# A change to a kernel

A Trainium2 kernel in Tile. Each change is traced through the code before it is run; then its result is given, and at the end why.

## The inputs

From the reference program:

~~~python
D_MODEL = 1024
BATCH = 1
SEQ = 256
DEPTH = 2
GRID_W = 64
CTX_LEN = 256
MIX_WIDTH = 2 * D_MODEL
SSD_WIDTH = D_MODEL
SSD_HEAD_DIM = 64
SSD_HEADS = SSD_WIDTH // SSD_HEAD_DIM
SSD_GROUPS = 2
SSD_HPG = SSD_HEADS // SSD_GROUPS
SSD_STATE = 128
SSD_CHUNK = 128
CONV_K = 3
CONV_CH = SSD_WIDTH + 2 * SSD_GROUPS * SSD_STATE
GLA_HEADS = 4
GLA_V_WIDTH = MIX_WIDTH - SSD_WIDTH
GLA_K_WIDTH = GLA_V_WIDTH // 2
GLA_DK = GLA_K_WIDTH // GLA_HEADS
GLA_DV = GLA_V_WIDTH // GLA_HEADS
GLA_GATE_RANK = 16
GLA_GATE_NORM = 16.0
GLA_CHUNK = 64
D_FF = 4 * D_MODEL
EPS = 1e-6
IN_COLS = (2 * SSD_WIDTH + 2 * SSD_GROUPS * SSD_STATE + 2 * SSD_HEADS
           + 2 * GLA_K_WIDTH + 2 * GLA_V_WIDTH + 2 * GLA_GATE_RANK)
kernel_name = 'hybrid_ssd_gla_prefix_dit_block'
_drawn_inputs = setup_inputs
def setup_inputs(seed: int = 0) -> dict:
    key = jax.random.key(seed)
    ks = jax.random.split(key, 24)
    D = D_MODEL
    f32 = jnp.float32
    def nrm(k, shape, scale):
        return jax.random.normal(k, shape, f32) * scale
    dt0 = jnp.exp(jax.random.uniform(ks[10], (DEPTH, 2, SSD_HEADS), f32)
                  * (math.log(0.1) - math.log(0.001)) + math.log(0.001))
    return {
        'x': nrm(ks[0], (BATCH, SEQ, D), 1.0),
        'c': nrm(ks[1], (BATCH, D), 1.0),
        'ctx': nrm(ks[2], (BATCH, CTX_LEN, D), 1.0),
        'c_ctx': nrm(ks[3], (D,), 1.0),
        'w_ada': nrm(ks[4], (DEPTH, D, 6 * D), 0.5 * D ** -0.5),
        'b_ada': nrm(ks[5], (DEPTH, 6 * D), 0.02),
        'norm1_g': 1.0 + nrm(ks[6], (DEPTH, D), 0.02),
        'w_in': nrm(ks[7], (DEPTH, D, IN_COLS), D ** -0.5),
        'conv_w': nrm(ks[8], (DEPTH, CONV_K, CONV_K, CONV_CH), 1.0 / CONV_K),
        'conv_b': nrm(ks[9], (DEPTH, CONV_CH), 0.02),
        'dt_bias': dt0 + jnp.log(-jnp.expm1(-dt0)),
        'a_log': jnp.log(jax.random.uniform(ks[11], (DEPTH, 2, SSD_HEADS), f32, minval=1.0, maxval=16.0)),
        'd_skip': 1.0 + nrm(ks[12], (DEPTH, 2, SSD_HEADS), 0.02),
        'ssd_norm_g': 1.0 + nrm(ks[13], (DEPTH, SSD_WIDTH), 0.02),
        'gla_w2': nrm(ks[14], (DEPTH, 2, GLA_GATE_RANK, GLA_K_WIDTH), GLA_GATE_RANK ** -0.5),
        'gla_b2': nrm(ks[15], (DEPTH, 2, GLA_K_WIDTH), 0.02),
        'gla_norm_g': 1.0 + nrm(ks[16], (DEPTH, GLA_DV), 0.02),
        'w_out': nrm(ks[17], (DEPTH, MIX_WIDTH, D), MIX_WIDTH ** -0.5),
        'norm2_g': 1.0 + nrm(ks[18], (DEPTH, D), 0.02),
        'w_ff1': nrm(ks[19], (DEPTH, D, D_FF), D ** -0.5),
        'w_ff2': nrm(ks[20], (DEPTH, D_FF, D), D_FF ** -0.5),
        'final_norm_g': 1.0 + nrm(ks[21], (D,), 0.02),
    }
def setup_inputs(seed=0):
    import zlib
    import numpy as np
    out = dict(_drawn_inputs(seed))
    spreads = {}
    factors = {'norm1_g': 4.978,
     'conv_b': 26.261,
     'd_skip': 200.0,
     'ssd_norm_g': 52.018,
     'gla_b2': 8.0,
     'gla_norm_g': 26.95,
     'norm2_g': 12.348,
     'final_norm_g': 20.732}
    for name, (base, spread) in spreads.items():
        noise = np.random.default_rng([zlib.crc32(name.encode()), seed]).standard_normal(out[name].shape)
        drawn = base * np.exp(spread * noise) if base else spread * noise
        out[name] = __import__('jax').numpy.asarray(drawn.astype(out[name].dtype))
    for name, factor in factors.items():
        out[name] = (out[name] * factor).astype(out[name].dtype)
    return out
~~~

## The kernel

This version passes the check below. Parts that the changes do not touch are left out, as marked.

~~~python
from contextlib import ExitStack
import concourse.bass as bass
import concourse.tile as tile
from concourse import mybir
from concourse.masks import make_identity
from concourse._compat import with_exitstack
F32 = mybir.dt.float32
BF16 = mybir.dt.bfloat16
F32R = mybir.dt.float32r
I32 = mybir.dt.int32
AF = mybir.ActivationFunctionType
ALU = mybir.AluOpType
PSUM = bass.MemoryType.PSUM
P = 128
D = 1024
KD = D // P
T = 512
EPS = 1e-6
C_Z, C_X, C_B, C_C, C_DT, C_Q, C_K, C_V, C_R, C_GA = (
    0, 1024, 2048, 2304, 2560, 2592, 3104, 3616, 4640, 5664)
@with_exitstack
def hybrid_kernel(ctx, tc, x, c, ctx_in, c_ctx, w_ada, b_ada, norm1_g, w_in, conv_w, conv_b,
# ... lines 23 to 25 left out
    V, S, G, PE = nc.vector, nc.scalar, nc.gpsimd, nc.tensor
    cp = ctx.enter_context(tc.tile_pool(name="cp", bufs=1))
    wp = ctx.enter_context(tc.tile_pool(name="wp", bufs=3))
    acc = ctx.enter_context(tc.tile_pool(name="acc", bufs=4, space=PSUM))
    spp = ctx.enter_context(tc.tile_pool(name="spp", bufs=4, space=PSUM))
    AHEAD = 700
    uid = [0]
    pool = [None]
    def nm(s):
        uid[0] += 1
        return f"{s}{uid[0]}"
    def spt():
        return spp.tile([P, 512], F32, tag="sp", name=nm("sp"))
    def act_(o, i, f, **kw):
        return S.activation(o, i, f, **kw)
    ident = cp.tile([P, P], F32, name="ident")
    make_identity(nc, ident)
    ones = cp.tile([P, 1], F32, name="ones")
    V.memset(ones, 1.0)
    mle_i = cp.tile([P, P], I32, name="mle_i")
    mge_i = cp.tile([P, P], I32, name="mge_i")
    mle = cp.tile([P, P], F32, name="mle")
    mge = cp.tile([P, P], F32, name="mge")
    for t_, sgn in ((mle_i, 1), (mle, 1), (mge_i, -1), (mge, -1)):
        G.memset(t_, 1)
        G.affine_select(t_, t_, pattern=[[sgn, P]], compare_op=ALU.is_ge, fill=0.0, base=0,
                        channel_multiplier=-sgn)
    m128 = cp.tile([P, 513], BF16, name="m128")
    m64 = cp.tile([P, 513], BF16, name="m64")
    for t_, s_ in ((m128, 128), (m64, 64)):
        V.memset(t_, 1.0)
        V.memset(t_[:, 0:513:s_], 0.0)
    sel = cp.tile([P, 48], F32R, name="sel")
    V.tensor_tensor(sel, ident[:, 0:48], ident[:, 64:112], op=ALU.add)
    comb = cp.tile([P, 2], F32, name="comb")
# ... lines 61 to 63 left out
    hT = cp.tile([P, KD, T], F32, name="hT")
    mods = [cp.tile([P, 48, 2], F32, name=f"mod{l}") for l in range(2)]
    gc1 = [cp.tile([P, KD, 2], F32, name=f"gc1_{l}") for l in range(2)]
    gc2 = [cp.tile([P, KD, 2], F32, name=f"gc2_{l}") for l in range(2)]
    cs = cp.tile([P, KD, 32], F32, name="cs")
    dtb = [cp.tile([48, 1], F32, name=f"dtb{l}") for l in range(2)]
    acol = [cp.tile([48, 1], F32, name=f"acol{l}") for l in range(2)]
    dsk = [cp.tile([P, 16], F32, name=f"dsk{l}") for l in range(2)]
    pA = cp.tile([P, P], F32, name="pA")
    pB = [cp.tile([P, 108], F32, name=f"pB{l}") for l in range(2)]
    pD = cp.tile([P, 84], F32, name="pD")
    with tc.tile_pool(name="st", bufs=1) as st:
        rD = st.tile([84, P], F32, name="rD")
# ... lines 77 to 85 left out
        for i in range(4):
            xt = st.tile([P, D], F32, name=f"xr{i}")
# ... lines 88 to 90 left out
        rA = st.tile([P, P], F32, name="rA")
# ... lines 92 to 94 left out
        rB = [st.tile([108, P], F32, name=f"rB{l}") for l in range(2)]
        for l in range(2):
            ld(rB[l], conv_w[l].rearrange("a b (f p) -> (a b f) p", p=P))
        dr = st.tile([P, 2, 2, 16], F32, name="dr")
        ld(dr, d_skip.unsqueeze(0).to_broadcast([P, 2, 2, 16]))
        for l in range(2):
# ... lines 101 to 107 left out
            V.tensor_scalar_mul(acol[l], acol[l], -1.0)
        def cols(dst, rows, n):
            ps = spt()
            PE.transpose(ps[:, 0:n], rows[0:n], ident[0:n, 0:n])
            V.tensor_copy(dst, ps[:, 0:n])
# ... lines 113 to 124 left out
    def bada(l, f):
        return pA[:, l * 48 + f:l * 48 + f + 1]
    cb_col = lambda l, f: pD[:, 16 + l * 12 + f:17 + l * 12 + f]
    sn_col = lambda l, f: pD[:, 40 + l * 8 + f:41 + l * 8 + f]
    b2_col = lambda l, d, h: pD[:, 56 + (l * 2 + d) * 4 + h:57 + (l * 2 + d) * 4 + h]
    fin_col = lambda f: pD[:, 72 + f:73 + f]
    gn_col = lambda l, f: pD[:, 80 + l * 2 + f:81 + l * 2 + f]
    cw_col = lambda l, ky, kx, f: pB[l][:, (ky * 3 + kx) * 12 + f:(ky * 3 + kx) * 12 + f + 1]
    def wraw(src, nk, ncol):
        raw = wp.tile([P, nk, ncol], F32, tag="wraw", name=nm("wr"))
        nc.sync.dma_start(raw, src.rearrange("(k p) c -> p k c", p=P))
        return raw
    def wsplit(raw, nk, ncol):
        hi = wp.tile([P, nk, ncol], F32R, tag="whi", name=nm("wh"))
        lo = wp.tile([P, nk, ncol], F32R, tag="wlo", name=nm("wl"))
        act_(hi, raw, AF.Copy)
        V.tensor_tensor(lo, raw, hi.bitcast(F32), op=ALU.subtract)
        return hi, lo
    def wblock(src, nk, ncol):
        with tc.high_priority(offset=AHEAD):
            return wsplit(wraw(src, nk, ncol), nk, ncol)
    def mm3(ps, a, b, start, stop):
        PE.matmul(ps, lhsT=a[0], rhs=b[0], start=start, stop=False)
        PE.matmul(ps, lhsT=a[0], rhs=b[1], start=False, stop=False)
        PE.matmul(ps, lhsT=a[1], rhs=b[0], start=False, stop=stop)
    def ada(l, blocks, rb=1):
        for b in blocks:
            ps = spt()
            for half in range(8 // rb):
                raw = pool[0].tile([P, rb, 512], F32, tag="t" if rb == 1 else "wada", name=nm("wa"))
                nc.sync.dma_start(raw, w_ada[l, half * rb * P:(half + 1) * rb * P, b * 512:b * 512 + 512]
                                  .rearrange("(k p) c -> p k c", p=P))
                for kk in range(rb):
                    k = half * rb + kk
                    j = k % 4
                    PE.matmul(ps[32 * j:32 * j + 32, :], lhsT=cs[:, k, :], rhs=raw[:, kk, :],
                              start=k < 4, stop=k >= 4, tile_position=(0, 32 * j))
            part = pool[0].tile([P, 512], F32, tag="t", name=nm("ada"))
            act_(part, ps, AF.Copy)
            p2 = spt()
            for i in range(4):
                PE.matmul(p2[:, 2 * i:2 * i + 2], lhsT=part[:, i * P:(i + 1) * P], rhs=comb,
                          start=True, stop=True)
            V.tensor_tensor(mods[l][:, b * 4:b * 4 + 4, :],
                            p2[:, 0:8].rearrange("p (a b) -> p a b", b=2),
                            pA[:, l * 48 + b * 4:l * 48 + b * 4 + 4].unsqueeze(2).to_broadcast([P, 4, 2]),
                            op=ALU.add)
    def gains(l, which):
        gc = (gc1, gc2)[which][l]
        s0 = 8 + 24 * which
        g0 = 96 + 16 * which + 8 * l
        V.scalar_tensor_tensor(gc, mods[l][:, s0:s0 + 8, :], 1.0,
                               pA[:, g0:g0 + 8].unsqueeze(2).to_broadcast([P, KD, 2]),
                               op0=ALU.add, op1=ALU.mult)
        return gc
    def rsqrt(src, n, mean, eps=EPS):
        v = cp.tile([P, n], F32, tag=f"rsv{n}", name=nm("rsv"), bufs=3)
        y = cp.tile([P, n], F32, tag=f"rsy{n}", name=nm("rsy"), bufs=3)
        t_ = cp.tile([P, n], F32, tag=f"rst{n}", name=nm("rst"), bufs=3)
        V.tensor_scalar(v, src, mean, eps, op0=ALU.mult, op1=ALU.add)
        act_(t_, v, AF.Ln)
        act_(y, t_, AF.Exp, scale=-0.5)
        V.tensor_tensor(t_, y, y, op=ALU.mult)
        V.tensor_tensor(t_, t_, v, op=ALU.mult)
        V.tensor_scalar(t_, t_, -0.5, 1.5, op0=ALU.mult, op1=ALU.add)
        V.tensor_tensor(y, y, t_, op=ALU.mult)
        return y
    def rms_stats(t0):
        n = (T - t0) // P
        ss = spt()
        for f in range(KD):
            sq = pool[0].tile([P, T], F32, tag="t", name=nm("sq"))
            act_(sq[:, t0:T], hT[:, f, t0:T], AF.Square)
            for i in range(n):
                PE.matmul(ss[:, i:i + 1], lhsT=sq[:, t0 + i * P:t0 + (i + 1) * P], rhs=ones,
                          start=f == 0 and i == 0, stop=f == KD - 1 and i == n - 1)
        return rsqrt(ss[:, 0:n], n, 1.0 / D)
    def segs(t0):
        return [(0, 256, 1), (256, 512, 0)] if t0 == 0 else [(256, 512, 0)]
    def norm_u(l, which, t0):
        y = rms_stats(t0)
        n = (T - t0) // P
        gc = gains(l, which)
        bc = spt()
        for i in range(n):
            PE.matmul(bc[:, t0 + i * P:t0 + (i + 1) * P], lhsT=y[:, i:i + 1].to_broadcast([P, P]),
                      rhs=ident, start=True, stop=True)
        u = []
        for f in range(KD):
            uh = pool[0].tile([P, T], F32R, tag="t", name=nm("uh"))
            ul = pool[0].tile([P, T], F32R, tag="t", name=nm("ul"))
            t_ = pool[0].tile([P, T], F32, tag="t", name=nm("nt"))
            V.tensor_tensor(t_[:, t0:T], hT[:, f, t0:T], bc[:, t0:T], op=ALU.mult)
            for a, b, v in segs(t0):
                V.tensor_scalar(t_[:, a:b], t_[:, a:b], gc[:, f, v:v + 1],
                                mods[l][:, 24 * which + f, v:v + 1], op0=ALU.mult, op1=ALU.add)
            act_(uh[:, t0:T], t_[:, t0:T], AF.Copy)
            V.tensor_tensor(ul[:, t0:T], t_[:, t0:T], uh[:, t0:T].bitcast(F32), op=ALU.subtract)
            u.append((uh, ul))
        return u
    def usl(u, k, a, b):
        return (u[k][0][:, a:b], u[k][1][:, a:b])
    def wsl(w, k, a, b):
        return (w[0][:, k, a:b], w[1][:, k, a:b])
    def proj_fm(w, u, c0, n, t0, evac, nk=KD):
        ncol = 256 if n % 256 == 0 else 128
        bk = 1024 // ncol
        for b in range(n // ncol):
            cc = c0 + b * ncol
            ws = [wblock(w[i * bk * P:(i + 1) * bk * P, cc:cc + ncol], bk, ncol) for i in range(nk // bk)]
            for f in range(ncol // P):
                ps = acc.tile([P, T], F32, tag="acc", name=nm("acc"))
                for k in range(nk):
                    mm3(ps[:, t0:T], wsl(ws[k // bk], k % bk, f * P, (f + 1) * P), usl(u, k, t0, T),
                        k == 0, k == nk - 1)
                with tc.high_priority(offset=AHEAD):
                    evac(b * (ncol // P) + f, ps)
    def proj_fk(w, u, c0, t0, evac, f0=0):
        pss = [acc.tile([P, T], F32, tag="acc", name=nm("acc")) for _ in range(4)]
        for b in range(4):
            wb = wblock(w[b * 2 * P:(b + 1) * 2 * P, c0:c0 + 512], 2, 512)
            for kk in range(2):
                k = b * 2 + kk
                for f in range(4):
                    mm3(pss[f][:, t0:T], wsl(wb, kk, f * P, (f + 1) * P), usl(u, k, t0, T), k == 0, k == KD - 1)
        for f in range(4):
            with tc.high_priority(offset=AHEAD):
                evac(f0 + f, pss[f])
    def proj_tm(w, u, c0, t0, evac):
        tl = list(range(t0 // P, 4))
        pss = {i: acc.tile([P, T], F32, tag="acc", name=nm("acc")) for i in tl}
        for b in range(4):
            wb = wblock(w[b * 2 * P:(b + 1) * 2 * P, c0:c0 + 512], 2, 512)
            for i in tl:
                for kk in range(2):
                    k = b * 2 + kk
                    mm3(pss[i], usl(u, k, i * P, (i + 1) * P), wsl(wb, kk, 0, 512), k == 0, k == KD - 1)
        for i in tl:
            with tc.high_priority(offset=AHEAD):
                evac(i, pss[i])
    def small(l, u):
        wv = w_in[l].rearrange("(k p) c -> p k c", p=P)
        w2 = mp.tile([112, 512], F32, tag="w2", name=nm("w2"), bufs=1)
        ps = acc.tile([P, T], F32, tag="acc", name=nm("acc"))
        for b in range(2):
            raw = wp.tile([P, 4, 112], F32, tag="wraw", name=nm("wr"))
# ... lines 271 to 281 left out
        ga = mp.tile([112, T], F32, tag="ga", name=nm("ga"), bufs=1)
        act_(ga[64:112], ps[64:112], AF.Copy)
        sA = mp.tile([112, T], F32, tag="t", name=nm("sA"))
        sB = mp.tile([112, T], F32, tag="t", name=nm("sB"))
        t1 = mp.tile([48, T], F32, tag="t", name=nm("t1"))
        t2 = mp.tile([48, T], F32, tag="t", name=nm("t2"))
        ahl = mp.tile([112, T], F32R, tag="ahl", name=nm("ahl"), bufs=1)
# ... lines 289 to 292 left out
        act_(t2, t2, AF.Exp, scale=-1.0)
        act_(t2, t2, AF.Ln, bias=1.0)
        V.scalar_tensor_tensor(t1, t1, 0.0, t2, op0=ALU.max, op1=ALU.add)
# ... lines 296 to 311 left out
        for s_ in (sA, sB):
# ... lines 313 to 315 left out
            tm = mp.tile([P, 4, 112], F32, tag=f"tm{len(tms)}", name=nm("tm"), bufs=1)
            act_(tm, pt[:, 0:448].rearrange("p (i r) -> p i r", r=112), AF.Copy)
            tms.append(tm)
        naf = mp.tile([P, 4, 16], F32, tag="naf", name=nm("naf"), bufs=1)
        V.tensor_scalar_mul(naf, tms[0][:, :, 0:16], -1.0)
        decs = []
        for d in range(2):
            pd = spt()
            row = P - 1 if d == 0 else 0
            for i in range(4):
                PE.matmul(pd[:, i * 16:i * 16 + 16], lhsT=ident[:, row:row + 1].to_broadcast([P, P]),
                          rhs=tms[1][:, i, 32 * d:32 * d + 16], start=True, stop=True)
            dec = mp.tile([P, 4, 16], F32, tag=f"dec{d}", name=nm("dec"), bufs=1)
            V.tensor_copy(dec, pd[:, 0:64].rearrange("p (i r) -> p i r", r=16))
            decs.append(dec)
        return dict(ga=ga, w2=w2, ahl=ahl, tm1=tms[0], naf=naf, tm2=tms[1], dec=decs)
    def mt(n="t"):
        return mp.tile([P, T], F32, tag="t", name=nm(n))
    def conv(l, f, ps, t0, dst):
        a = mt("cv")
        act_(a[:, t0:T], ps[:, t0:T], AF.Identity, bias=cb_col(l, f), scale=cw_col(l, 1, 1, f))
        if t0 == 0:
            for kx, o0, i0 in ((0, 1, 0), (2, 0, 1)):
                V.scalar_tensor_tensor(a[:, o0:o0 + 255], ps[:, i0:i0 + 255], cw_col(l, 1, kx, f),
                                       a[:, o0:o0 + 255], op0=ALU.mult, op1=ALU.add)
        a3 = a[:, 256:512].rearrange("p (y x) -> p y x", x=64)
        p3 = ps[:, 256:512].rearrange("p (y x) -> p y x", x=64)
        for ky in range(3):
            for kx in range(3):
                if ky == 1 and kx == 1:
                    continue
                y0, y1 = max(0, 1 - ky), min(4, 5 - ky)
                x0, x1 = max(0, 1 - kx), min(64, 65 - kx)
                V.scalar_tensor_tensor(a3[:, y0:y1, x0:x1],
                                       p3[:, y0 + ky - 1:y1 + ky - 1, x0 + kx - 1:x1 + kx - 1],
                                       cw_col(l, ky, kx, f), a3[:, y0:y1, x0:x1],
                                       op0=ALU.mult, op1=ALU.add)
        act_(dst[:, t0:T], a[:, t0:T], AF.Silu)
    def bcast(ap, n):
        return ap.unsqueeze(2).to_broadcast([ap.shape[0], ap.shape[1], n])
    def to_tok(src, dst):
        ps = spt()
        for i in range(4):
            PE.transpose(ps[:, i * P:(i + 1) * P], src[:, i * P:(i + 1) * P], ident)
        act_(dst, ps.rearrange("p (i c) -> p i c", c=P), AF.Copy)
    def to_heads(slabs, tl, gcol):
        t0 = tl[0] * P
        ps = spt()
        for i in tl:
            PE.transpose(ps[:, i * P:(i + 1) * P], slabs(i), ident)
        hh = mp.tile([P, T], F32R, tag="t", name=nm("hh"))
        hl = mp.tile([P, T], F32R, tag="t", name=nm("hl"))
        act_(hh[:, t0:T], ps[:, t0:T], AF.Copy, scale=gcol)
        V.scalar_tensor_tensor(hl[:, t0:T], ps[:, t0:T], gcol, hh[:, t0:T].bitcast(F32),
                               op0=ALU.mult, op1=ALU.subtract)
        return hh, hl
    def ssd_in(l, g, u, t0, after=None):
        r = {}
        xt = mp.tile([P, 4, 512], F32, tag="A", bufs=NA, name=nm("xt"))
        r["x"] = xt
        def evX(f, ps):
            sx = mt("sx")
            conv(l, g * 4 + f, ps, 0, sx)
            to_tok(sx, xt[:, :, f * P:(f + 1) * P])
        if after is not None:
            proj_fk(w_in[l], u, C_X + g * 512, 0, evX)
            r["sm"] = after()
        else:
            proj_fm(w_in[l], u, C_X + g * 512, 512, 0, evX)
        r["B"] = mt("BT")
        r["C"] = mt("CT")
        bt = mt("Bt").rearrange("p (i c) -> p i c", c=P)
        r["Bt"] = bt
        def evB(f, ps):
            conv(l, 8 + g, ps, 0, r["B"])
            to_tok(r["B"], bt)
        proj_fm(w_in[l], u, C_B + g * P, P, 0, evB)
        proj_fm(w_in[l], u, C_C + g * P, P, t0, lambda f, ps: conv(l, 10 + g, ps, t0, r["C"]))
        zt = mp.tile([P, 4, 512], F32, tag="A", bufs=NA, name=nm("zt"))
        r["z"] = zt
        proj_tm(w_in[l], u, C_Z + g * 512, t0, lambda i, ps: act_(zt[:, i, :], ps, AF.Silu))
        return r
    def ssd_scan(l, g, r, sm, t0):
        tl = list(range(t0 // P, 4))
        n = len(tl)
        BT, CT, Bt, xt, zt = r["B"], r["C"], r["Bt"], r["x"], r["z"]
        tm1, tm2, dec, ahl, naf = sm["tm1"], sm["tm2"], sm["dec"], sm["ahl"], sm["naf"]
        x4 = xt.rearrange("p i (h q) -> p i h q", q=64)
        y = mp.tile([P, 4, 512], F32, tag="A", bufs=NA, name=nm("y"))
        H = {}
        for d, order in ((0, (0, 1, 2, 3)), (1, (1, 0, 3, 2))):
            prev = None
            hst = mp.tile([P, 3, 512], F32, tag="A", bufs=NA, name=nm("H"))
            for idx, i in enumerate(order):
                H[d, i] = prev
                if idx == 3:
                    break
                xw = mt("xw")
                V.tensor_tensor(xw.rearrange("p (h q) -> p h q", q=64), x4[:, i],
                                bcast(tm2[:, i, 64 + 32 * d + 8 * g:72 + 32 * d + 8 * g], 64), op=ALU.mult)
                ps = spt()
                PE.matmul(ps, lhsT=Bt[:, i, :], rhs=xw, start=True, stop=True)
                nh = hst[:, idx]
                if prev is None:
                    act_(nh, ps, AF.Copy)
                else:
                    V.tensor_tensor(nh.rearrange("p (h q) -> p h q", q=64),
                                    prev.rearrange("p (h q) -> p h q", q=64),
# ... lines 424 to 429 left out
        for i in tl:
            for d in range(2):
                if H[d, i] is None:
                    continue
                ps = spt()
                PE.matmul(ps, lhsT=CT[:, i * P:(i + 1) * P], rhs=H[d, i], start=True, stop=True)
                e = bcast(tm2[:, i, 32 * d + 8 * g:32 * d + 8 * g + 8], 64)
                t_ = mt("yo")
                V.tensor_tensor(t_.rearrange("p (h q) -> p h q", q=64),
                                ps.rearrange("p (h q) -> p h q", q=64), e, op=ALU.mult)
                V.tensor_tensor(y[:, i], y[:, i], t_, op=ALU.add)
        pc = spt()
        for i in tl:
            PE.matmul(pc[:, i * P:(i + 1) * P], lhsT=BT[:, i * P:(i + 1) * P], rhs=CT[:, i * P:(i + 1) * P],
                      start=True, stop=True)
        cbf, cbb = mt("cbf"), mt("cbb")
        def v3(t_):
            return t_[:, t0:T].rearrange("p (i t) -> p i t", t=P)
        for dst, m in ((cbf, mle), (cbb, mge)):
            V.tensor_tensor(v3(dst), v3(pc), m.unsqueeze(1).to_broadcast([P, n, P]), op=ALU.mult)
        for hp in range(4):
            py = spt()
            for hh in range(2):
                hg = g * 8 + hp * 2 + hh
                gm = mt("gm")
                w = mt("w")
                for d in range(2):
                    pa = spt()
                    rr = 32 * d + hg
                    PE.matmul(pa[:, t0:T], lhsT=sel[0:112, rr:rr + 1].to_broadcast([112, P]),
                              rhs=ahl[:, t0:T], start=True, stop=True)
                    if d == 0:
                        for i in tl:
                            sl = slice(i * P, (i + 1) * P)
                            act_(gm[:, sl], pa[:, sl], AF.Identity, bias=naf[:, i, hg:hg + 1])
                    else:
                        for i in tl:
                            sl = slice(i * P, (i + 1) * P)
                            V.scalar_tensor_tensor(gm[:, sl], pa[:, sl], tm1[:, i, rr:rr + 1], gm[:, sl],
                                                   op0=ALU.subtract, op1=ALU.min)
                act_(gm[:, t0:T], gm[:, t0:T], AF.Exp)
                for i in tl:
                    sl = slice(i * P, (i + 1) * P)
                    act_(w[:, sl], cbf[:, sl], AF.Copy, scale=tm1[:, i, 64 + hg:65 + hg])
                    V.scalar_tensor_tensor(w[:, sl], cbb[:, sl], tm1[:, i, 96 + hg:97 + hg], w[:, sl],
                                           op0=ALU.mult, op1=ALU.add)
                V.tensor_tensor(w[:, t0:T], w[:, t0:T], gm[:, t0:T], op=ALU.mult)
                for i in tl:
                    PE.matmul(py[:, i * P + hh * 64:i * P + hh * 64 + 64], lhsT=w[:, i * P:(i + 1) * P],
# ... lines 479 to 481 left out
        ss = cp.tile([P, 4], F32, tag="ss", name=nm("ss"), bufs=2)
        for i in tl:
            V.tensor_tensor(y[:, i], y[:, i], zt[:, i], op=ALU.mult)
            act_(mt("sq"), y[:, i], AF.Square, accum_out=ss[:, i:i + 1])
        rs = rsqrt(ss[:, tl[0]:4], n, 1.0 / 512)
        for i in tl:
            V.tensor_scalar(y[:, i], y[:, i], rs[:, i - tl[0]:i - tl[0] + 1], None, op0=ALU.mult)
        return [to_heads(lambda i: y[:, i, f * P:(f + 1) * P], tl, sn_col(l, g * 4 + f)) for f in range(4)]
    def gla_in(l, p, u, t0):
        r = {"q": [], "k": []}
        def ev(key, t0_):
            def f_(f, ps):
                t_ = mt(key)
                act_(t_[:, t0_:T], ps[:, t0_:T], AF.Copy)
                r[key].append(t_)
            return f_
        proj_fm(w_in[l], u, C_K + p * 256, 256, 0, ev("k", 0))
        proj_fm(w_in[l], u, C_Q + p * 256, 256, t0, ev("q", t0))
        vt = mp.tile([P, 4, 512], F32, tag="A", bufs=NA, name=nm("vt"))
        rt = mp.tile([P, 4, 512], F32, tag="A", bufs=NA, name=nm("rt"))
        proj_tm(w_in[l], u, C_V + p * 512, 0, lambda i, ps: act_(vt[:, i, :], ps, AF.Copy))
        proj_tm(w_in[l], u, C_R + p * 512, t0, lambda i, ps: act_(rt[:, i, :], ps, AF.Silu))
        r["v"], r["r"] = vt, rt
        return r
    def gla_head(l, h, r, sm, t0):
        hh = h % 2
# ... lines 508 to 510 left out
        q, k, vt, rt = r["q"][hh], r["k"][hh], r["v"], r["r"]
        vsl = lambda i: vt[:, i, hh * 256:hh * 256 + 256]
        ql, kl, dc = [], [], []
        def v4(t_):
            return t_.rearrange("p (i s t) -> p i s t", s=2, t=64)
        for d in range(2):
            pg = spt()
            PE.matmul(pg, lhsT=sm["w2"][64 + 32 * d:80 + 32 * d, h * P:(h + 1) * P],
                      rhs=sm["ga"][64 + 32 * d:80 + 32 * d, :], start=True, stop=True)
            t1, t2 = mt("g1"), mt("g2")
            b2 = b2_col(l, d, h)
            V.tensor_scalar(t1, pg, b2, 0.0, op0=ALU.add, op1=ALU.min)
            act_(t2, pg, AF.Abs, bias=b2)
            act_(t2, t2, AF.Exp, scale=-1.0)
            act_(t2, t2, AF.Ln, bias=1.0)
            V.tensor_tensor(t1, t1, t2, op=ALU.subtract)
            if d == 0:
                V.tensor_tensor_scan(t2, m64[:, 0:T], t1, 0.0, op0=ALU.mult, op1=ALU.add)
            else:
                V.tensor_tensor_scan(t2[:, ::-1], m64[:, 1:T + 1][:, ::-1], t1[:, ::-1], 0.0,
                                     op0=ALU.mult, op1=ALU.add)
            act_(t1, t2, AF.Exp, scale=1.0 / 16)
            act_(t2, t2, AF.Exp, scale=-1.0 / 16)
            dd = mp.tile([P, 4, 2], F32, tag="dd", name=nm("dd"), bufs=4)
            e4 = v4(t1)
            V.tensor_copy(dd, e4[:, :, :, 63 if d == 0 else 0])
            qk = mp.tile([P, 2, 4, 3, 64], F32, tag="A", bufs=NA, name=nm("qk"))
            qq, kk = qk[:, 0], qk[:, 1]
            for s in range(2):
                V.scalar_tensor_tensor(qq[:, i0:4, 2 * s, :], v4(q)[:, i0:4, s], float(P) ** -0.5,
                                       e4[:, i0:4, s], op0=ALU.mult, op1=ALU.mult)
            V.tensor_tensor(kk[:, :, 0:3:2, :], v4(k), v4(t2), op=ALU.mult)
            first, second = (0, 1) if d == 0 else (1, 0)
            V.tensor_tensor(qq[:, i0:4, 1, :], qq[:, i0:4, 2 * second, :],
                            bcast(dd[:, i0:4, first], 64), op=ALU.mult)
# ... lines 546 to 550 left out
        sst = mp.tile([P, 2, 3, 256], F32, tag="A", bufs=NA, name=nm("St"))
        for d, order in ((0, (0, 1, 2, 3)), (1, (1, 0, 3, 2))):
            ko = 64 if d == 0 else 0
            pk = spt()
            km = mt("km")
            o3 = order[:3]
            for i in o3:
                PE.transpose(pk[:, i * P:(i + 1) * P], kl[d][:, i, ko:ko + P], ident)
            lo_, hi_ = min(o3) * P, (max(o3) + 1) * P
            if d == 0:
                act_(km[:, lo_:hi_], pk[:, lo_:hi_], AF.Copy)
            else:
                act_(km[:, 0:256], pk[:, 0:256], AF.Copy)
                act_(km[:, 384:512], pk[:, 384:512], AF.Copy)
            prev = None
            first, second = (0, 1) if d == 0 else (1, 0)
            for idx, i in enumerate(order):
                St[d, i] = prev
                if idx == 3:
                    break
                ps = spt()
                PE.matmul(ps[:, 0:256], lhsT=km[:, i * P:(i + 1) * P], rhs=vsl(i), start=True, stop=True)
                ns = sst[:, d, idx]
                d1 = dc[d][:, i, first:first + 1]
                d2 = dc[d][:, i, second:second + 1]
                if prev is None:
                    act_(ns, ps[:, 0:256], AF.Copy, scale=d2)
                else:
                    V.scalar_tensor_tensor(ns, prev, d1, ps[:, 0:256], op0=ALU.mult, op1=ALU.add)
                    V.tensor_scalar(ns, ns, d2, None, op0=ALU.mult)
                prev = ns
        att = []
        for d in range(2):
            pa = spt()
            for i in tl:
                for s in range(2):
                    PE.matmul(pa[64 * s:64 * s + 64, i * P:(i + 1) * P], lhsT=kl[d][:, i, 128 * s:128 * s + 64],
                              rhs=ql[d][:, i, 64 * s:64 * s + P], start=True, stop=True,
                              tile_position=(0, 64 * s))
            at = mt("at")
            G.memset(at, 0.0)
            m = mle_i if d == 0 else mge_i
            V.copy_predicated(at[:, t0:T].rearrange("p (i t) -> p i t", t=P),
                              m.unsqueeze(1).to_broadcast([P, n, P]),
                              pa[:, t0:T].rearrange("p (i t) -> p i t", t=P))
            att.append(at)
        V.tensor_tensor(att[0][:, t0:T], att[0][:, t0:T], att[1][:, t0:T], op=ALU.add)
        ss = cp.tile([P, 4], F32, tag="ss", name=nm("ss"), bufs=2)
        pos = {}
        for i in tl:
            if i % 2 == 0:
                po = spt()
            p_ = po[:, (i % 2) * 256:(i % 2) * 256 + 256]
            pos[i] = p_
            ops = [(att[0][:, i * P:(i + 1) * P], vsl(i))]
            for d in range(2):
                if St[d, i] is not None:
                    ops.append((ql[d][:, i, 64 * d:64 * d + P], St[d, i]))
            for j, (a, b) in enumerate(ops):
                PE.matmul(p_, lhsT=a, rhs=b, start=j == 0, stop=j == len(ops) - 1)
            act_(mt("sq")[:, 0:256], p_, AF.Square, accum_out=ss[:, i:i + 1])
        rs = rsqrt(ss[:, i0:4], n, 1.0 / 256)
        ozs = {}
        for i in tl:
            if i % 2 == 0:
                ozs[i] = mp.tile([P, 2, 256], F32, tag="t", name=nm("oz"))
                ozs[i + 1] = ozs[i]
            V.scalar_tensor_tensor(ozs[i][:, i % 2], pos[i], rs[:, i - i0:i - i0 + 1], rt[:, i, hh * 256:hh * 256 + 256],
                                   op0=ALU.mult, op1=ALU.mult)
        return [to_heads(lambda i: ozs[i][:, i % 2, f * P:(f + 1) * P], tl, gn_col(l, f)) for f in range(2)]
    def add_res(l, which, t0):
        def ev(f, ps):
            for a, b, v in segs(t0):
                V.scalar_tensor_tensor(hT[:, f, a:b], ps[:, a:b], mods[l][:, 16 + 24 * which + f, v:v + 1],
                                       hT[:, f, a:b], op0=ALU.mult, op1=ALU.add)
        return ev
    def out_part(l, row0, hd, t0):
        proj_fm(w_out[l, row0:row0 + 512], hd, 0, D, t0, add_res(l, 0, t0), nk=4)
    def ff(l, u, t0, hook):
        for qt in range(4):
            hid = []
            def ev(f, ps):
                hh = fp.tile([P, T], F32R, tag="t", name=nm("fh"))
                hl = fp.tile([P, T], F32R, tag="t", name=nm("fl"))
                t_ = fp.tile([P, T], F32, tag="t", name=nm("ft"))
                act_(t_[:, t0:T], ps[:, t0:T], AF.Relu)
                act_(hh[:, t0:T], t_[:, t0:T], AF.Square)
                V.tensor_tensor(t_[:, t0:T], t_[:, t0:T], t_[:, t0:T], op=ALU.mult)
                V.tensor_tensor(hl[:, t0:T], t_[:, t0:T], hh[:, t0:T].bitcast(F32), op=ALU.subtract)
                hid.append((hh, hl))
            if qt == 0:
                proj_fk(w_ff1[l], u, 0, t0, ev)
                proj_fm(w_ff1[l], u, 512, 512, t0, ev)
            else:
                proj_fm(w_ff1[l], u, qt * 1024, 1024, t0, ev)
            hook(qt)
            proj_fm(w_ff2[l, qt * 1024:(qt + 1) * 1024], hid, 0, D, t0, add_res(l, 1, t0))
    NA, NT = 7, 39
    with tc.tile_pool(name="sa", bufs=6, reuse_waits="tile") as sa:
        pool[0] = sa
        ada(0, range(0, 4), 4)
    for l in range(2):
        t0 = 0 if l == 0 else 256
        with tc.tile_pool(name=f"mp{l}", bufs=NT, reuse_waits="tile") as mp:
            pool[0] = mp
            u = norm_u(l, 0, 0)
            s0 = ssd_in(l, 0, u, t0, lambda: small(l, u))
            sm = s0["sm"]
            if l == 0:
                ada(0, (4, 5))
            hs0 = ssd_scan(l, 0, s0, sm, t0)
            s1 = ssd_in(l, 1, u, t0)
            out_part(l, 0, hs0, t0)
            hs1 = ssd_scan(l, 1, s1, sm, t0)
            g0 = gla_in(l, 0, u, t0)
            if l == 0:
                ada(0, range(6, 9))
            hg0 = gla_head(l, 0, g0, sm, t0) + gla_head(l, 1, g0, sm, t0)
            g1 = gla_in(l, 1, u, t0)
            if l == 0:
                ada(0, range(9, 12))
            hg1 = gla_head(l, 2, g1, sm, t0) + gla_head(l, 3, g1, sm, t0)
            out_part(l, 512, hs1, t0)
            out_part(l, 1024, hg0, t0)
            out_part(l, 1536, hg1, t0)
        with tc.tile_pool(name=f"fp{l}", bufs=54, reuse_waits="tile") as fp:
            pool[0] = fp
            u = norm_u(l, 1, t0)
            ff(l, u, t0, (lambda qt: ada(1, range(qt * 3, qt * 3 + 3))) if l == 0 else (lambda qt: None))
    with tc.tile_pool(name="op", bufs=4, reuse_waits="tile") as op:
        pool[0] = op
        pts = []
        for i in range(2):
            for b in range(2):
                pts.append((i, b, acc.tile([P, T], F32, tag="acc", name=nm("acc"))))
        for f in range(KD):
            V.tensor_scalar(hT[:, f, 0:256], hT[:, f, 256:T], fin_col(f), None, op0=ALU.mult)
            for i, b, ps in pts:
                if f // 4 == b:
                    PE.transpose(ps[:, f % 4 * P:f % 4 * P + P], hT[:, f, i * P:(i + 1) * P], ident)
        y = rms_stats(256)
        for i, b, ps in pts:
            ot = op.tile([P, 512], F32, tag="ot", name=nm("ot"))
# ... lines 694 to 698 left out
_INS = ['x', 'c', 'ctx', 'c_ctx', 'w_ada', 'b_ada', 'norm1_g', 'w_in', 'conv_w', 'conv_b', 'dt_bias', 'a_log',
        'd_skip', 'ssd_norm_g', 'gla_w2', 'gla_b2', 'gla_norm_g', 'w_out', 'norm2_g', 'w_ff1', 'w_ff2',
        'final_norm_g']
_OUTS = [((1, 256, 1024), 'float32')]
def kernel(**inputs):
# ... lines 704 to 710 left out
    for name in _INS:
        a = _np.ascontiguousarray(inputs[name])
        arrays[f"in_{name}_dram"] = a
        args.append(nc.dram_tensor(f"in_{name}_dram", a.shape, _mybir.dt.from_np(a.dtype), kind="ExternalInput").ap())
    for i, (shape, dtype) in enumerate(_OUTS):
        dt = _mybir.dt.from_np(_np.dtype(dtype))
        args.append(nc.dram_tensor(f"out_{i}_dram", shape, dt, kind="ExternalOutput").ap())
# ... lines 718 to 723 left out
~~~

## The check

Each version is built for the chip and then run in the instruction-level simulator with its race detector on. The run must end, and the outputs must be finite and agree with the reference within bounds. A version can fail by a data race, a semaphore race, a deadlock, NaN or inf, wrong values, a read of memory that it has not written, or a refusal by the build. The simulator fills memory that was never written with NaN and refuses most reads of bytes that still belong to an earlier tile. Tile gives a tile its slot at its first write; tiles of one tag take their slots in the order in which the code first writes them, while other ready work may be reordered; a deadlock over slots is found when the kernel is built. The race detector takes semaphore waits and drains, with what follows from them, as order. Queue order serves between TensorE's matmuls and transposes, except in the row-tile case below; on another engine it does not order a compute instruction's write after an earlier compute instruction's read, whatever the distance. It also counts as data races, when nothing orders them, two engines on one PSUM bank and 32-partition quadrant, reads included; two matmuls from different row tiles of one tiling mode into one bank and quadrant; and two Pool instructions in which different Q7 cores both read or both write the same 16 partitions, the cores being counted from each operand's start partition. A wait on an engine's compute instruction covers its earlier compute instructions. Most reads of SBUF or PSUM bytes last written under another tensor's name are refused, padding included.

## Change 1, to the kernel above

~~~diff
--- before.py
+++ after.py
@@ -140,28 +140,38 @@
         act_(hi, raw, AF.Copy)
         V.tensor_tensor(lo, raw, hi.bitcast(F32), op=ALU.subtract)
         return hi, lo
+    fill = []
+    nblk = [0]
+    def filler():
+        if fill and nblk[0] >= 4:
+            nblk[0] = 0
+            ada(*fill.pop(0))
     def wblock(src, nk, ncol):
+        nblk[0] += 1
         with tc.high_priority(offset=AHEAD):
             return wsplit(wraw(src, nk, ncol), nk, ncol)
     def mm3(ps, a, b, start, stop):
         PE.matmul(ps, lhsT=a[0], rhs=b[0], start=start, stop=False)
         PE.matmul(ps, lhsT=a[0], rhs=b[1], start=False, stop=False)
         PE.matmul(ps, lhsT=a[1], rhs=b[0], start=False, stop=stop)
-    def ada(l, blocks, rb=1):
+    def ada(l, blocks, rb=2):
         for b in blocks:
-            ps = spt()
+            ps = acc.tile([P, 512], F32, tag="acc", name=nm("acc"))
             for half in range(8 // rb):
-                raw = pool[0].tile([P, rb, 512], F32, tag="t" if rb == 1 else "wada", name=nm("wa"))
-                nc.sync.dma_start(raw, w_ada[l, half * rb * P:(half + 1) * rb * P, b * 512:b * 512 + 512]
-                                  .rearrange("(k p) c -> p k c", p=P))
+                src = w_ada[l, half * rb * P:(half + 1) * rb * P, b * 512:b * 512 + 512]
+                if rb == 2:
+                    raw = wraw(src, rb, 512)
+                else:
+                    raw = pool[0].tile([P, rb, 512], F32, tag="wada", name=nm("wa"))
+                    nc.sync.dma_start(raw, src.rearrange("(k p) c -> p k c", p=P))
                 for kk in range(rb):
                     k = half * rb + kk
                     j = k % 4
                     PE.matmul(ps[32 * j:32 * j + 32, :], lhsT=cs[:, k, :], rhs=raw[:, kk, :],
                               start=k < 4, stop=k >= 4, tile_position=(0, 32 * j))
-            part = pool[0].tile([P, 512], F32, tag="t", name=nm("ada"))
+            part = cp.tile([P, 512], F32, tag="part", name=nm("ada"))
             act_(part, ps, AF.Copy)
-            p2 = spt()
+            p2 = acc.tile([P, 512], F32, tag="acc", name=nm("acc"))
             for i in range(4):
                 PE.matmul(p2[:, 2 * i:2 * i + 2], lhsT=part[:, i * P:(i + 1) * P], rhs=comb,
                           start=True, stop=True)
@@ -230,6 +240,7 @@
         ncol = 256 if n % 256 == 0 else 128
         bk = 1024 // ncol
         for b in range(n // ncol):
+            filler()
             cc = c0 + b * ncol
             ws = [wblock(w[i * bk * P:(i + 1) * bk * P, cc:cc + ncol], bk, ncol) for i in range(nk // bk)]
             for f in range(ncol // P):
@@ -251,6 +262,7 @@
             with tc.high_priority(offset=AHEAD):
                 evac(f0 + f, pss[f])
     def proj_tm(w, u, c0, t0, evac):
+        filler()
         tl = list(range(t0 // P, 4))
         pss = {i: acc.tile([P, T], F32, tag="acc", name=nm("acc")) for i in tl}
         for b in range(4):
@@ -331,8 +343,12 @@
         return dict(ga=ga, w2=w2, ahl=ahl, tm1=tms[0], naf=naf, tm2=tms[1], dec=decs)
     def mt(n="t"):
         return mp.tile([P, T], F32, tag="t", name=nm(n))
+    def bt_(n="b"):
+        return mp.tile([P, T], F32, tag="bc", bufs=7, name=nm(n))
+    def sc(n="s"):
+        return mp.tile([P, T], F32, tag="s", bufs=NS, name=nm(n))
     def conv(l, f, ps, t0, dst):
-        a = mt("cv")
+        a = mp.tile([P, T], F32, tag="cv", bufs=NC, name=nm("cv"))
         act_(a[:, t0:T], ps[:, t0:T], AF.Identity, bias=cb_col(l, f), scale=cw_col(l, 1, 1, f))
         if t0 == 0:
             for kx, o0, i0 in ((0, 1, 0), (2, 0, 1)):
@@ -350,7 +366,9 @@
                                        p3[:, y0 + ky - 1:y1 + ky - 1, x0 + kx - 1:x1 + kx - 1],
                                        cw_col(l, ky, kx, f), a3[:, y0:y1, x0:x1],
                                        op0=ALU.mult, op1=ALU.add)
+        dst = a if dst is None else dst
         act_(dst[:, t0:T], a[:, t0:T], AF.Silu)
+        return dst
     def bcast(ap, n):
         return ap.unsqueeze(2).to_broadcast([ap.shape[0], ap.shape[1], n])
     def to_tok(src, dst):
@@ -374,17 +392,16 @@
         xt = mp.tile([P, 4, 512], F32, tag="A", bufs=NA, name=nm("xt"))
         r["x"] = xt
         def evX(f, ps):
-            sx = mt("sx")
-            conv(l, g * 4 + f, ps, 0, sx)
+            sx = conv(l, g * 4 + f, ps, 0, None)
             to_tok(sx, xt[:, :, f * P:(f + 1) * P])
         if after is not None:
             proj_fk(w_in[l], u, C_X + g * 512, 0, evX)
             r["sm"] = after()
         else:
             proj_fm(w_in[l], u, C_X + g * 512, 512, 0, evX)
-        r["B"] = mt("BT")
-        r["C"] = mt("CT")
-        bt = mt("Bt").rearrange("p (i c) -> p i c", c=P)
+        r["B"] = bt_("BT")
+        r["C"] = bt_("CT")
+        bt = bt_("Bt").rearrange("p (i c) -> p i c", c=P)
         r["Bt"] = bt
         def evB(f, ps):
             conv(l, 8 + g, ps, 0, r["B"])
@@ -410,7 +427,7 @@
                 H[d, i] = prev
                 if idx == 3:
                     break
-                xw = mt("xw")
+                xw = sc("xw")
                 V.tensor_tensor(xw.rearrange("p (h q) -> p h q", q=64), x4[:, i],
                                 bcast(tm2[:, i, 64 + 32 * d + 8 * g:72 + 32 * d + 8 * g], 64), op=ALU.mult)
                 ps = spt()
@@ -434,7 +451,7 @@
                 ps = spt()
                 PE.matmul(ps, lhsT=CT[:, i * P:(i + 1) * P], rhs=H[d, i], start=True, stop=True)
                 e = bcast(tm2[:, i, 32 * d + 8 * g:32 * d + 8 * g + 8], 64)
-                t_ = mt("yo")
+                t_ = sc("yo")
                 V.tensor_tensor(t_.rearrange("p (h q) -> p h q", q=64),
                                 ps.rearrange("p (h q) -> p h q", q=64), e, op=ALU.mult)
                 V.tensor_tensor(y[:, i], y[:, i], t_, op=ALU.add)
@@ -442,7 +459,7 @@
         for i in tl:
             PE.matmul(pc[:, i * P:(i + 1) * P], lhsT=BT[:, i * P:(i + 1) * P], rhs=CT[:, i * P:(i + 1) * P],
                       start=True, stop=True)
-        cbf, cbb = mt("cbf"), mt("cbb")
+        cbf, cbb = sc("cbf"), sc("cbb")
         def v3(t_):
             return t_[:, t0:T].rearrange("p (i t) -> p i t", t=P)
         for dst, m in ((cbf, mle), (cbb, mge)):
@@ -451,8 +468,8 @@
             py = spt()
             for hh in range(2):
                 hg = g * 8 + hp * 2 + hh
-                gm = mt("gm")
-                w = mt("w")
+                gm = sc("gm")
+                w = sc("w")
                 for d in range(2):
                     pa = spt()
                     rr = 32 * d + hg
@@ -482,7 +499,7 @@
         ss = cp.tile([P, 4], F32, tag="ss", name=nm("ss"), bufs=2)
         for i in tl:
             V.tensor_tensor(y[:, i], y[:, i], zt[:, i], op=ALU.mult)
-            act_(mt("sq"), y[:, i], AF.Square, accum_out=ss[:, i:i + 1])
+            act_(sc("sq"), y[:, i], AF.Square, accum_out=ss[:, i:i + 1])
         rs = rsqrt(ss[:, tl[0]:4], n, 1.0 / 512)
         for i in tl:
             V.tensor_scalar(y[:, i], y[:, i], rs[:, i - tl[0]:i - tl[0] + 1], None, op0=ALU.mult)
@@ -491,7 +508,7 @@
         r = {"q": [], "k": []}
         def ev(key, t0_):
             def f_(f, ps):
-                t_ = mt(key)
+                t_ = bt_(key)
                 act_(t_[:, t0_:T], ps[:, t0_:T], AF.Copy)
                 r[key].append(t_)
             return f_
@@ -517,7 +534,7 @@
             pg = spt()
             PE.matmul(pg, lhsT=sm["w2"][64 + 32 * d:80 + 32 * d, h * P:(h + 1) * P],
                       rhs=sm["ga"][64 + 32 * d:80 + 32 * d, :], start=True, stop=True)
-            t1, t2 = mt("g1"), mt("g2")
+            t1, t2 = sc("g1"), sc("g2")
             b2 = b2_col(l, d, h)
             V.tensor_scalar(t1, pg, b2, 0.0, op0=ALU.add, op1=ALU.min)
             act_(t2, pg, AF.Abs, bias=b2)
@@ -552,7 +569,7 @@
         for d, order in ((0, (0, 1, 2, 3)), (1, (1, 0, 3, 2))):
             ko = 64 if d == 0 else 0
             pk = spt()
-            km = mt("km")
+            km = sc("km")
             o3 = order[:3]
             for i in o3:
                 PE.transpose(pk[:, i * P:(i + 1) * P], kl[d][:, i, ko:ko + P], ident)
@@ -587,7 +604,7 @@
                     PE.matmul(pa[64 * s:64 * s + 64, i * P:(i + 1) * P], lhsT=kl[d][:, i, 128 * s:128 * s + 64],
                               rhs=ql[d][:, i, 64 * s:64 * s + P], start=True, stop=True,
                               tile_position=(0, 64 * s))
-            at = mt("at")
+            at = sc("at")
             G.memset(at, 0.0)
             m = mle_i if d == 0 else mge_i
             V.copy_predicated(at[:, t0:T].rearrange("p (i t) -> p i t", t=P),
@@ -596,7 +613,7 @@
             att.append(at)
         V.tensor_tensor(att[0][:, t0:T], att[0][:, t0:T], att[1][:, t0:T], op=ALU.add)
         ss = cp.tile([P, 4], F32, tag="ss", name=nm("ss"), bufs=2)
-        pos = {}
+        pos, ozs = {}, {}
         for i in tl:
             if i % 2 == 0:
                 po = spt()
@@ -608,13 +625,12 @@
                     ops.append((ql[d][:, i, 64 * d:64 * d + P], St[d, i]))
             for j, (a, b) in enumerate(ops):
                 PE.matmul(p_, lhsT=a, rhs=b, start=j == 0, stop=j == len(ops) - 1)
-            act_(mt("sq")[:, 0:256], p_, AF.Square, accum_out=ss[:, i:i + 1])
+            if i % 2 == 0:
+                oz = sc("oz").rearrange("p (i c) -> p i c", c=256)
+            ozs[i] = oz
+            act_(oz[:, i % 2], p_, AF.Square, accum_out=ss[:, i:i + 1])
         rs = rsqrt(ss[:, i0:4], n, 1.0 / 256)
-        ozs = {}
         for i in tl:
-            if i % 2 == 0:
-                ozs[i] = mp.tile([P, 2, 256], F32, tag="t", name=nm("oz"))
-                ozs[i + 1] = ozs[i]
             V.scalar_tensor_tensor(ozs[i][:, i % 2], pos[i], rs[:, i - i0:i - i0 + 1], rt[:, i, hh * 256:hh * 256 + 256],
                                    op0=ALU.mult, op1=ALU.mult)
         return [to_heads(lambda i: ozs[i][:, i % 2, f * P:(f + 1) * P], tl, gn_col(l, f)) for f in range(2)]
@@ -626,7 +642,7 @@
         return ev
     def out_part(l, row0, hd, t0):
         proj_fm(w_out[l, row0:row0 + 512], hd, 0, D, t0, add_res(l, 0, t0), nk=4)
-    def ff(l, u, t0, hook):
+    def ff(l, u, t0):
         for qt in range(4):
             hid = []
             def ev(f, ps):
@@ -643,9 +659,8 @@
                 proj_fm(w_ff1[l], u, 512, 512, t0, ev)
             else:
                 proj_fm(w_ff1[l], u, qt * 1024, 1024, t0, ev)
-            hook(qt)
             proj_fm(w_ff2[l, qt * 1024:(qt + 1) * 1024], hid, 0, D, t0, add_res(l, 1, t0))
-    NA, NT = 7, 39
+    NA, NT, NS, NC = 6, 25, 8, 3
     with tc.tile_pool(name="sa", bufs=6, reuse_waits="tile") as sa:
         pool[0] = sa
         ada(0, range(0, 4), 4)
@@ -653,30 +668,32 @@
         t0 = 0 if l == 0 else 256
         with tc.tile_pool(name=f"mp{l}", bufs=NT, reuse_waits="tile") as mp:
             pool[0] = mp
+            if l == 0:
+                fill += [(0, (b,)) for b in range(4, 12)]
             u = norm_u(l, 0, 0)
             s0 = ssd_in(l, 0, u, t0, lambda: small(l, u))
             sm = s0["sm"]
-            if l == 0:
-                ada(0, (4, 5))
             hs0 = ssd_scan(l, 0, s0, sm, t0)
             s1 = ssd_in(l, 1, u, t0)
+            hs1 = ssd_scan(l, 1, s1, sm, t0)
             out_part(l, 0, hs0, t0)
-            hs1 = ssd_scan(l, 1, s1, sm, t0)
             g0 = gla_in(l, 0, u, t0)
-            if l == 0:
-                ada(0, range(6, 9))
             hg0 = gla_head(l, 0, g0, sm, t0) + gla_head(l, 1, g0, sm, t0)
             g1 = gla_in(l, 1, u, t0)
-            if l == 0:
-                ada(0, range(9, 12))
             hg1 = gla_head(l, 2, g1, sm, t0) + gla_head(l, 3, g1, sm, t0)
             out_part(l, 512, hs1, t0)
             out_part(l, 1024, hg0, t0)
             out_part(l, 1536, hg1, t0)
-        with tc.tile_pool(name=f"fp{l}", bufs=54, reuse_waits="tile") as fp:
+            while fill:
+                ada(*fill.pop(0))
+        with tc.tile_pool(name=f"fp{l}", bufs=56, reuse_waits="tile") as fp:
             pool[0] = fp
+            if l == 0:
+                fill += [(1, (b,)) for b in range(12)]
             u = norm_u(l, 1, t0)
-            ff(l, u, t0, (lambda qt: ada(1, range(qt * 3, qt * 3 + 3))) if l == 0 else (lambda qt: None))
+            ff(l, u, t0)
+            while fill:
+                ada(*fill.pop(0))
     with tc.tile_pool(name="op", bufs=4, reuse_waits="tile") as op:
         pool[0] = op
         pts = []
~~~

### Trace

1. Hunks in order.
- `fill`, `nblk`, `filler()`: one queued `ada` block is emitted once four `wblock` calls have passed.
- `ada`: default `rb=2`; `ps` and `p2` move from "sp" to "acc"; `raw` comes from `wraw` (tag "wraw", 3 slots); `part` moves to `cp`, tag "part", one slot.
- `filler()` is added at the head of each `proj_fm` block and of `proj_tm`.
- New `mp` tags "bc" (7), "s" (`NS`=8), "cv" (`NC`=3); `conv` may apply Silu in place.
- `ssd_in`: `sx` is the "cv" tile; B, C, Bt go to "bc".
- `ssd_scan`: xw, yo, cbf, cbb, gm, w, sq go to "s".
- `gla_in`: q, k go to "bc". `gla_head`: g1, g2, km, at, oz go to "s"; Square writes into `oz`.
- `ff` loses its hook. `NA` 7→6, `NT` 39→25, `fp` 54→56.
- Main loop: explicit `ada` calls become `fill` queues; `out_part(l, 0, hs0, t0)` moves after `hs1 = ssd_scan(...)`.

2. Is `mods[0]` written before the first `add_res`? It reads `mods[l][:, 16 + f]`, f=0..7, columns 16..23, which are blocks 4 and 5. `nblk` by hand for l=0: `proj_fk` adds 4; `small` shows no `wblock` in its printed lines; the B projection's `filler()` sees 4 and emits block 4; B adds 1 (ncol=128, bk=8), C adds 1, Z sees 2 and adds 4, giving 6. The first block of the s1 X projection emits block 5. Both precede `out_part(0, 0, ...)`. Blocks 6..11 are drained by `while fill` before `norm_u(0, 1, 0)`, and layer 1's twelve blocks are emitted before `norm_u(1, 0, 0)`. Every column has its writer in time.

3. Can `ada` on "acc" starve? `filler()` runs before a block allocates its own `ps`, and in `proj_tm` before `pss`. Earlier "acc" tiles are released by evacuations already emitted. `ps` is released by `act_(part, ps, AF.Copy)`, which precedes the writes to `p2`; `part` is released by the four matmuls of its own block. The `[P, 2, 512]` raw tile is 4096 B per partition, equal to the `wblock` raw tiles (4×256×4 B), and each is released by its two matmuls. The matmuls go to column tiles `(0, 32 * j)` on separate quadrants with `start=k < 4`, so each group clears only its own quadrant's bits.

4. SBUF space in `mp`, per partition. Before: "A" 7×8 KiB = 56, "t" 39×2 = 78, total 134 KiB. After: "A" 48, "t" 50, "bc" 14, "s" 16, "cv" 6, total 134 KiB. `part` adds 2 KiB in `cp`, and `fp` grows by 4 KiB to 112 KiB, under the `mp` footprint. Growth is 2 KiB; the full total cannot be formed because allocations in `small` and the setup are partly left out.

5. Tag "t" with 25 slots, l=0: which tiles are held, and until when?
- `norm_u` returns 8 pairs `(uh, ul)` = 16 tiles. Their last reader is `proj_tm(w_in[l], u, C_R + p * 512, ...)` in `g1 = gla_in(l, 1, u, t0)`.
- `to_heads` still allocates `hh` and `hl` with `tag="t"`. `ssd_scan` returns `for f in range(4)`: 8 tiles. Each `gla_head` returns 2 pairs: 4 tiles, so 8 for `hg0`.
- During `norm_u`: at f=7 there are 14 held plus `t_`, `uh`, `ul` = 17. `small` adds sA, sB, t1, t2 = 20, released inside it. Both fit.
- After `hs0`: 16 + 8 = 24 held, one slot free.

6. Does `hs1` fit? The new order is `s1 = ssd_in`, `hs1 = ssd_scan(l, 1, s1, sm, t0)`, then `out_part(l, 0, hs0, t0)`. `hs1` needs 8 more: 32 against 25. The first `hh` takes slot 25. The first `hl` needs a 26th, and gets one only when an `hs0` or `u` tile is released. `hs0` is read only in `out_part(l, 0, ...)`; each `hs0` tile is read as `usl(u, k, t0, T)` in all 4 blocks × 2 `f`, so none is released before the last block. That is later in the code than the `hs1` writes. Whether it can run first depends on reordering. The `pool[0]` is not used by `ada` at `rb=2`. So `out_part(0)` can be scheduled ahead, release 8 slots, and let `hs1` complete at 24 held. This point resolves by reordering.

7. Does `hg0` fit? After step 6 the holders are `u` (16) and `hs1` (8) = 24. `hs1` is read only by `out_part(l, 512, hs1, t0)`, placed after `hg1`. `gla_head(l, 0)` calls `to_heads` for f=0: `hh` takes the 25th slot, `hl` waits. In all `hg0` needs 8. Releases possible: `u` after `gla_in(l, 1)`, or `hs1` after `out_part(512)`. The weight tiles of `out_part(512)` are tag "wraw", first written in code order after those of `gla_in(l, 1)`, so both routes require `gla_in(l, 1)` to finish without `hg0`. Question: can it?

8. Tag "bc", 7 slots, for `gla_in(1)`. g0 holds k0, k1, q0, q1; g1 needs four more, 8 in all. q0 and k0 are last read while `qk` is built in `gla_head(l, 0)`, before `to_heads`, so two slots come back. "bc" does not block.

9. Tag "A", 6 slots, first-written in code order: vt0, rt0; head 0: qk, qk, sst; head 1: qk, qk, sst; then vt1, rt1. So `vt1` cannot take a slot until head 1's `sst` has been first written. Head 0 holds vt0, rt0, qk, qk, sst = 5. Its qk and sst are released after the `po` matmuls, before `to_heads`. Head 1 then holds 5, given "s" and "sp" slots.

10. Tag "sp", 4 slots, code order. In head 0, `to_heads` f=0 takes `ps = spt()`, read by the stalled `hl` write, so it stays held. f=1 takes another `ps`, whose `hh` is stalled: 2 held, 2 free. "s": `oz` tiles are released once the transposes run. Head 1 runs on 2 banks: `pg` one at a time; `pk` is released by the `km` copy; `ps`, `pa` in turn; the two `po` tiles at i=0 and i=2 are both held until `rs`, using exactly 2. They release after the `ozs` writes. Head 1's `to_heads` then takes both: all 4 "sp" held. By then vt0, rt0, qk and sst are released.

11. `gla_in(1)` uses "acc", weights, "bc" and "A" only, with no `spt()`; `ada` fillers now use "acc" too. So it can finish, releasing all 16 `u` tiles. Then `hg0` (8) + `hs1` (8) + `hg1` (8) = 24 ≤ 25. The cycle suspected in steps 7 to 10 has an exit, provided the scheduler runs later work past the stalled writes, which the stated rule permits. Lines 546 to 550 of `gla_head` and parts of `ssd_scan` are left out.

12. Recheck of step 6 against "A": `ssd_scan(1)` holds xt, zt, y, two hst = 5; `ssd_in(1)`'s xt needs the 6th while group 0 is live, and zt waits for a group 0 release, such as an hst once the matmuls with `rhs=H[d, i]` have read it. "s" peak: cbf, cbb, gm, w = 4; in `gla_head` att0, att1, two oz = 4. Both under 8.

13. In-place operands. `act_(dst, a, Silu)` with `dst = a` is an exact overlap on ScalarE, and evX passes t0=0, so all 512 columns read by `to_tok` are written. `oz[:, i % 2]` is written by Square, then overwritten by VectorE, which waits on `rs`, which follows `ss`. For l=1, tl=[2,3], i=2 allocates `po` and `oz`.

14. Weighing. No unwritten read, race or wrong value appears. Slot demand on "t" exceeds 25 in program order at two points (32 at `hs1`, 32 at `hg0`), and each is relieved by work that depends on no stalled tile. The riskiest access is the `hl` write in head 0's `to_heads`, freed by the last `proj_tm(w_in[l], u, C_R + p * 512, ...)` of `gla_in(1)`. The margin is one "t" slot and zero "sp" banks, so a build-time deadlock is the main alternative, with lack of space after it. The forecast is a pass.

Verdict before the run: it passes the check (chance of passing: 62 in 100).

### Result

The version passed the check.

## Why change 1 passed

A near version deadlocked:

~~~text
DeadlockException: Deadlock detected!
Tile wr88_555 (needed by I-556, InstDMACopy from kernel.py::135) is waiting for a slot of tag 'wraw' of pool 'wp' (bufs=3); all of that tag's slots are held by wr85_543, wr86_547, wr87_551.
Tile acc84_542 (needed by I-545, InstMatmult from kernel.py::168) is waiting for a slot of tag 'acc' of pool 'acc' (bufs=4); all of that tag's slots are held by acc71_448, acc72_449, acc73_450, acc74_451.
If the tiles on a line above must be live at the same time, raise bufs= for their tag or give some of them another tag.
  line 731, in kernel: with _tile.TileContext(nc) as tc:
~~~

From that version to this one:

~~~diff
--- before.py
+++ after.py
@@ -143,8 +143,10 @@
     fill = []
     nblk = [0]
+    def filler():
+        if fill and nblk[0] >= 4:
+            nblk[0] = 0
+            ada(*fill.pop(0))
     def wblock(src, nk, ncol):
         nblk[0] += 1
-        if fill and nblk[0] % 4 == 0:
-            ada(*fill.pop(0))
         with tc.high_priority(offset=AHEAD):
             return wsplit(wraw(src, nk, ncol), nk, ncol)
@@ -239,4 +241,5 @@
         bk = 1024 // ncol
         for b in range(n // ncol):
+            filler()
             cc = c0 + b * ncol
             ws = [wblock(w[i * bk * P:(i + 1) * bk * P, cc:cc + ncol], bk, ncol) for i in range(nk // bk)]
@@ -260,4 +263,5 @@
                 evac(f0 + f, pss[f])
     def proj_tm(w, u, c0, t0, evac):
+        filler()
         tl = list(range(t0 // P, 4))
         pss = {i: acc.tile([P, T], F32, tag="acc", name=nm("acc")) for i in tl}
~~~

The risk is `ada`, which now draws `ps` and `p2` from "acc" (4 slots) and `raw` from "wraw" (3 slots), the projections' own tags. The rule comes from the check's description and the message: a tile gets its slot at first write, one tag's tiles are first written in code order, and a slot cycle stops the build.

The near version called `ada(*fill.pop(0))` inside `wblock` at `nblk[0] % 4 == 0`. The fourth call is b=3 of `proj_fk`, the first caller of `wblock`. The message names no function, but counted in the near version its lines 135 and 168 are the DMA in `wraw` and the first matmul of `ada`, and the numbering fits: `pss` is acc71 to acc74, three `wblock` calls take nine names, acc84 is `ada`'s `ps`. I-545 waits for "acc", held by four unfinished accumulations. Their last weight block queues on "wraw" behind wr88_555, which waits on wr85_543, wr86_547 and wr87_551, readable only once acc84_542 has a slot.

This version calls `filler()` at the head of a `proj_fm` block and before `pss` in `proj_tm`, never in `proj_fk`. Every earlier "acc" tile then has all its matmuls and its evacuation emitted. The original kernel had the same `pss` lines, protected because `ada` used `spt()` and `pool[0]`, between projections. The chip: not run.

The trace in hindsight. The forecast was right. Step 3 decided it: `filler()` runs before a block's `ps` and before `pss`. Step 14 ranked the "t" shortage as riskiest instead; the pass settles that doubt (32 tiles against 25, steps 6 to 11) and the space doubt of step 4, for build and simulator only.

Step 2 is false in "Blocks 6..11 are drained by `while fill`": on the printed lines `filler()` emits 6 at s1's B projection, 7 in `out_part(l, 0, hs0, t0)`, 8 to 10 in `g0`, 11 at `g1`'s K projection, leaving the queue empty. The writers still come in time.

Step 12 counts one tile too many in "att0, att1, two oz = 4": the last read of att1 is the add into `att[0]`, which precedes the matmuls whose output is squared into `oz`, so att1 and `oz` are never live together. The bound of 8 holds all the same.

Steps 2, 5, 8 and 12 rested partly on left-out lines of `small`, `gla_head` and `ssd_scan`.

To carry over. When work is interleaved into a projection and takes tiles from the projection's own PSUM and weight tags, check at each insertion point how many slots are held by accumulations whose remaining weight loads come later in the code. If those fill the PSUM tag, and the inserted work's own weight tiles, readable only once it has a PSUM slot, fill the weight tag, the insertion closes a slot cycle.
